# A change to a kernel

A Trainium2 kernel in Tile for eight cores. Each change is traced through the code before it is run; then its result is given, and at the end why.

## The inputs

From the reference program:

~~~python
D_MODEL = 1024
BATCH = 1
SEQ = 256
DEPTH = 1
GRID_W = 64
CTX_LEN = 256
N_HEADS = 8
N_KV_HEADS = 2
Q_PER_KV = N_HEADS // N_KV_HEADS
HEAD_DIM = 64
ATTN_WIDTH = N_HEADS * HEAD_DIM
KV_WIDTH = N_KV_HEADS * HEAD_DIM
WINDOW = 128
ATTN_BLOCK = 128
SGU_HEADS = 8
SGU_HEAD_DIM = 64
SGU_WIDTH = SGU_HEADS * SGU_HEAD_DIM
SGU_CHUNK = 128
MIX_WIDTH = ATTN_WIDTH + SGU_WIDTH
KV_START = ATTN_WIDTH
KV_END = ATTN_WIDTH + 2 * KV_WIDTH
IN_WIDTH = KV_END + 2 * SGU_WIDTH
N_EXPERTS = 32
TOP_K = 4
D_FF_EXPERT = 1024
SWIGLU_LIMIT = 7.0
SWIGLU_ALPHA = 1.702
MOE_BLOCK = 256
ROPE_THETA = 10000.0
EPS = 1e-6
N_MOD = 6
kernel_name = "hybrid_swa_sgu_moe_dit_block"
_drawn_inputs = setup_float32
def setup_float32(seed: int = 0) -> dict:
    key = jax.random.key(0)
    ks = jax.random.split(key, 27)
    f32 = jnp.float32
    def nrm(k, shape, scale):
        return jax.random.normal(k, shape, f32) * scale
    def gain(k, shape):
        return 1.0 + 0.02 * jax.random.normal(k, shape, f32)
    L = DEPTH
    return {
        "x": nrm(ks[0], (BATCH, SEQ, D_MODEL), 1.0),
        "c": nrm(ks[1], (BATCH, D_MODEL), 1.0),
        "ctx": nrm(ks[2], (BATCH, CTX_LEN, D_MODEL), 1.0),
        "c_ctx": nrm(ks[3], (D_MODEL,), 1.0),
        "w_ada": nrm(ks[4], (L, D_MODEL, N_MOD * D_MODEL), 0.5 * D_MODEL ** -0.5),
        "b_ada": nrm(ks[5], (L, N_MOD * D_MODEL), 0.02),
        "g_pre_mix": gain(ks[6], (L, D_MODEL)),
        "g_post_mix": gain(ks[7], (L, D_MODEL)),
        "g_pre_ffn": gain(ks[8], (L, D_MODEL)),
        "g_post_ffn": gain(ks[9], (L, D_MODEL)),
        "w_in": nrm(ks[10], (L, D_MODEL, IN_WIDTH), D_MODEL ** -0.5),
        "b_in": nrm(ks[11], (L, IN_WIDTH), 0.02),
        "attn_sink": nrm(ks[12], (L, N_HEADS), 0.5),
        "sgu_ln_g": gain(ks[13], (L, SGU_WIDTH)),
        "sgu_ln_b": nrm(ks[14], (L, SGU_WIDTH), 0.02),
        "sgu_w": nrm(ks[15], (L, SGU_HEADS, SGU_CHUNK, SGU_CHUNK), SGU_CHUNK ** -0.5),
        "sgu_b": gain(ks[16], (L, SGU_HEADS, SGU_CHUNK)),
        "g_attn_out": gain(ks[17], (L, ATTN_WIDTH)),
        "g_sgu_out": gain(ks[18], (L, SGU_WIDTH)),
        "w_out": nrm(ks[19], (L, MIX_WIDTH, D_MODEL), MIX_WIDTH ** -0.5),
        "b_out": nrm(ks[20], (L, D_MODEL), 0.02),
        "w_router": nrm(ks[21], (L, D_MODEL, N_EXPERTS), D_MODEL ** -0.5),
        "b_router": nrm(ks[22], (L, N_EXPERTS), 0.01),
        "w_gate_up": nrm(ks[23], (L, N_EXPERTS, D_MODEL, 2 * D_FF_EXPERT), D_MODEL ** -0.5),
        "b_gate_up": nrm(ks[24], (L, N_EXPERTS, 2 * D_FF_EXPERT), 0.02),
        "w_down": nrm(ks[25], (L, N_EXPERTS, D_FF_EXPERT, D_MODEL), D_FF_EXPERT ** -0.5),
        "b_down": nrm(ks[26], (L, N_EXPERTS, D_MODEL), 0.02),
    }
def setup_float32(seed=0):
    import zlib
    import numpy as np
    out = dict(_drawn_inputs(seed))
    spreads = {}
    factors = {'g_pre_mix': 3.45,
     'g_post_mix': 3.133,
     'g_post_ffn': 8.0,
     'attn_sink': 8.0,
     'sgu_ln_g': 5.034,
     'sgu_ln_b': 4.182,
     'sgu_b': 8.0,
     'g_attn_out': 6.46,
     'g_sgu_out': 4.519,
     'b_out': 4.286,
     'b_router': 3.298,
     'b_gate_up': 8.0,
     'b_down': 8.0}
    for name, (base, spread) in spreads.items():
        noise = np.random.default_rng([zlib.crc32(name.encode()), seed]).standard_normal(out[name].shape)
        drawn = base * np.exp(spread * noise) if base else spread * noise
        out[name] = jnp.asarray(drawn.astype(out[name].dtype))
    for name, factor in factors.items():
        out[name] = (out[name] * factor).astype(out[name].dtype)
    return out
def setup_inputs():
    return {k: jnp.asarray(v).astype(jnp.bfloat16) for k, v in setup_float32(0).items()}
~~~

## The kernel

This version passes the check below. Parts that the changes do not touch are left out, as marked.

~~~python
import numpy as np
import ml_dtypes
from contextlib import ExitStack
import concourse.bass as bass
import concourse.tile as tile
from concourse import mybir
BF = mybir.dt.bfloat16
F32 = mybir.dt.float32
F32R = mybir.dt.float32r
ACT = mybir.ActivationFunctionType
ALU = mybir.AluOpType
AX = mybir.AxisListType
ET = mybir.EngineType
PSUM = bass.MemoryType.PSUM
GROUPS = [list(range(8))]
# ... lines 16 to 52 left out
def bf_consts():
# ... lines 54 to 58 left out
    sel32 = (p[:, None] % 32 == p[None, :] % 32).astype(np.float32)
# ... lines 60 to 63 left out
def kernel(tc, ins, outs):
    nc = tc.nc
    out = outs[0]
    V, S, G, T = nc.vector, nc.scalar, nc.gpsimd, nc.tensor
# ... lines 68 to 71 left out
    with ExitStack() as es:
        cp = es.enter_context(tc.tile_pool(name="cp", bufs=1))
        wp = es.enter_context(tc.tile_pool(name="wp", bufs=1))
        es.enter_context(tc.manual_schedule(engines={ET.PE, ET.DVE, ET.Activation, ET.SP}))
        def wunit(name, dt=BF):
            return wp.tile([128, 4096 if dt is BF else 2048], dt, tag="w", bufs=NW, name=name)
        def W(shape, dt, name):
            return cp.tile(shape, dt, name=name)
# ... lines 80 to 82 left out
        nc.scalar.dma_start(crow[0:8, :], ins["c_ctx"][:].rearrange("(k p) -> k p", p=128))
        nc.scalar.dma_start(crow[8:16, :], ins["c"][0, :].rearrange("(k p) -> k p", p=128))
        S.activation(warm[:], warm[:], ACT.Tanh)
        wa_src = ins["w_ada"][0].rearrange("(k p) n -> p k n", p=128)
        wadaA = wunit("wadaA")[:, 0:2048].rearrange("p (k n) -> p k n", k=8)
        winst = []
        def wload(dst, src, depth=4):
            i = nc.sync.dma_start(dst, src)
            if len(winst) >= depth:
                tc.add_manual_dep(i.ins, winst[-depth].ins.name,
                                  mybir.DependencyInfo(mybir.DependencyClass.Sync, mybir.DependencyReason.DATA),
                                  reason="bound the loads in flight")
            winst.append(i)
        for m in range(2):
            wload(wadaA[:, 4 * m:4 * m + 4, :], wa_src[:, 4 * m:4 * m + 4, bass.ds(pid * 256, 256)], depth=3)
        xin = wunit("xin")[:].rearrange("p (t d) -> p t d", t=4)
        wload(xin[:, 0:2, :], ins["x"][0].rearrange("(t p) d -> p t d", p=128), depth=3)
        badar = W([1, 768], BF, "badar")
        nc.scalar.dma_start(badar[:, 0:256], ins["b_ada"][:, bass.ds(pid * 256, 256)])
        nc.scalar.dma_start(badar[:, 256:768], ins["b_ada"][:, bass.ds(2048 + pid * 512, 512)])
        vrow = W([1, 1953], BF, "vrow")
        nc.scalar.dma_start(vrow[:, 0:1792], ins["b_in"][:])
        rowsB = W([81, 128], BF, "rowsB")
        nc.scalar.dma_start(rowsB[0:8, :], ins["g_pre_mix"][0].rearrange("(q p) -> q p", p=128))
        win = wunit("win")[:, 0:2560].rearrange("p (k n) -> p k n", k=8)
        w_in = ins["w_in"][0].rearrange("(k p) n -> p k n", p=128)
        kvh = pid // 4
        offs = [pid * 64, 512 + kvh * 64, 640 + kvh * 64, 768 + pid * 64, 1280 + pid * 64]
        for i in range(5):
            wload(win[:, :, 64 * i:64 * i + 64], w_in[:, :, bass.ds(offs[i], 64)], depth=3)
        wload(xin[:, 2:4, :], ins["ctx"][0].rearrange("(t p) d -> p t d", p=128), depth=3)
# ... lines 114 to 117 left out
        rcb = W([32, 1285], BF, "rcb")
        nc.sync.dma_start(rcb[:], rc_d[:])
        wadaB = wunit("wadaB")[:].rearrange("p (k n) -> p k n", k=8)
        for m in range(4):
            wload(wadaB[:, 2 * m:2 * m + 2, :], wa_src[:, 2 * m:2 * m + 2, bass.ds(2048 + pid * 512, 512)], depth=3)
        mask = [bcst[:, 0:128], bcst[:, 128:256]]
        lstrict, iota, sel32b, bsel = (bcst[:, 128 * i:128 * i + 128] for i in (2, 3, 4, 5))
        identb = W([128, 128], BF, "identb")
        G.memset(identb[:], 1.0)
        G.affine_select(identb[:], identb[:], pattern=[[-1, 128]], compare_op=ALU.is_equal, fill=0.0, base=0, channel_multiplier=1)
        onesb = W([128, 512], BF, "onesb")
        V.memset(onesb[:], 1.0)
        hi4 = W([1, 4], BF, "hi4")
        V.memset(hi4[:], 0.0)
        V.memset(hi4[:, 0:2], 1.0)
        mh = W([128, 4], F32, "mh")
        V.memset(mh[:], -0.5)
        grow = W([32, 128], BF, "grow")
        V.memset(grow[:], 1.0)
        def gl_(dst, src):
            nc.gpsimd.dma_start(dst, src)
        gl_(vrow[:, 1792:1856], ins["sgu_ln_g"][:])
        gl_(vrow[:, 1856:1920], ins["sgu_ln_b"][:])
        gl_(vrow[:, 1920:1921], ins["attn_sink"][:])
        gl_(vrow[:, 1921:1953], ins["b_router"][:])
        wsg = W([128, 128], BF, "wsg")
# ... lines 144 to 147 left out
        colB = W([128, 81], F32, "colB")
        sel32 = W([128, 128], F32, "sel32")
        identf = W([128, 128], F32, "identf")
        bdn = W([4, 1024], BF, "bdn")
# ... lines 152 to 159 stand in the diff
        nc.sync.dma_start(grow[16:24, :], ins["g_pre_ffn"][0].rearrange("(j f) -> j f", f=128))
        nc.sync.dma_start(grow[24:32, :], ins["g_post_ffn"][0].rearrange("(j f) -> j f", f=128))
        nc.sync.dma_start(borow[:], ins["b_out"][0].rearrange("(j f) -> j f", f=256))
        nc.sync.dma_start(wrt[:], ins["w_router"][0].rearrange("(c p) e -> p c e", p=128))
        xv = ins["x"][0].rearrange("(t s i) d -> s t i d", t=2, s=8)
        for q in range(2):
            for half, off in ((0, 0), (64, 512)):
                for z in range(2):
                    r0 = off + 256 * q + 128 * z
                    wload(wov[q][half:half + 64, 2 * z:2 * z + 2, :],
                          ins["w_out"][0, r0:r0 + 128, :].rearrange("(h c) n -> c h n", c=64))
# ... lines 171 to 203 stand in the diff
                for k in range(8):
                    T.matmul(pmA[0:4, 0:256], cl[:, k, :], wadaA[:, k, :], start=False, stop=k == 7)
                V.tensor_copy(msA[:], pmA[0:4, 0:256])
                cc.remote_dma_broadcast_einops(mA_[:], msA[:], remote_sem=recv, repeat="R m (a f) -> S (R a) m f", sizes={"a": 2})
                cc.wait_inc(recv, 16, acquire=[mA_[:]])
            gl_(wsg[:], ins["sgu_w"][0, 0])
            gl_(rowsB[8:16, 0:64], ins["g_attn_out"][0].rearrange("(h c) -> h c", c=64))
# ... lines 211 to 390 stand in the diff
            gu = gl[:, :, 0:64]
            st = P_([128, 4], F32, "st")
            jk = P_([128, 64], BF, "jk")
# ... lines 394 to 405 stand in the diff
                for n in range(2):
# ... lines 407 to 414 stand in the diff
                mx = P_([128, 2], F32, "mx")
                nm = P_([128, 2], F32, "nm")
                Pm = [P_([128, 512], F32, f"P{n}") for n in range(2)]
                PT = [P_([128, 512], F32, f"PT{n}") for n in range(2)]
# ... lines 419 to 421 left out
                for n in range(2):
                    V.tensor_reduce(mx[:, n:n + 1], pss[n][:], axis=AX.X, op=ALU.max)
                    V.tensor_scalar(nm[:, n:n + 1], mx[:, n:n + 1], -0.125, nsink[:], op0=ALU.mult, op1=ALU.min)
                    S.activation(Pm[n][:], pss[n][:], ACT.Exp, bias=nm[:, n:n + 1], scale=0.125, accum_out=den[:, n:n + 1])
# ... lines 426 to 432 stand in the diff
                S.activation(den[:, 2 + n:3 + n], vb[:, 128:129], ACT.Exp, bias=nm[:, n:n + 1])
            ppt = [bank("ppt0"), bank("ppt1")]
# ... lines 435 to 460 stand in the diff
                m2 = P_([128, 2], F32, "m2")
                va = P_([128, 2], F32, "va")
                rv = P_([128, 2], F32, "rv")
                V.tensor_scalar_mul(mv[:], psa[:, 0:4], 1.0 / 512)
                V.tensor_mul(m2[:], mv[:, 0:2], mv[:, 0:2])
                V.tensor_sub(va[:], mv[:, 2:4], m2[:])
                V.tensor_scalar(va[:], va[:], 0.0, EPS, op0=ALU.max, op1=ALU.add)
                G.tensor_tensor(rv[:], va[:], mh[:, 0:2], op=ALU.pow)
                po = [bank("po0"), bank("po1")]
                def pv(n):
                    for j in range(4):
# ... lines 472 to 477 stand in the diff
                V.tensor_tensor(vn[:], vn[:], vb[:, 0:64].unsqueeze(1).to_broadcast([128, 2, 64]), op=ALU.mult)
                V.tensor_tensor(vn[:], vn[:], vb[:, 64:128].unsqueeze(1).to_broadcast([128, 2, 64]), op=ALU.add)
                pv(1)
                for n in range(2):
                    S.mul(osend[:, n, 0:64], po[n][:, 0:64], rd[:, n:n + 1])
                pmx = bank("pmx")
                T.matmul(pmx[:, 0:128], wsT[:], vn[:].rearrange("p t c -> p (t c)"), start=True, stop=True)
# ... lines 485 to 494 stand in the diff
                        o = 256 * (a % 2) + 128 * hf
                        T.matmul(pmod[a // 2][:, o:o + 128], modsel[:, 2 * a + hf, :], mod[:], start=True, stop=True)
                pbo = bank("pbo")
# ... lines 498 to 505 stand in the diff
                BO = P_([128, 512], F32, "BO")
                S.copy(BO[:], pbo[:])
                cc.wait_inc(recv, 16, acquire=[orecv[:]])
            gcat = colB[:, 8:16]
            pon = bank("pon")
            for h in range(8):
                T.transpose(pon[:, 32 * h:32 * h + 32], orecv[:, h, :], identf[0:32, 0:32])
# ... lines 513 to 518 left out
            onl = P_([128, 8, 32], BF, "onl")
            V.tensor_tensor(onT[:], pon[:, 0:256].rearrange("p (h t) -> p h t", h=8), gcat.unsqueeze(2).to_broadcast([128, 8, 32]), op=ALU.mult)
            V.tensor_copy(onh[:], onT[:])
            V.tensor_sub(onl[:], onT[:], onh[:])
            pmix = [bank("pmixa"), bank("pmixs")]
            pso = bank("pso")
            def mixmm(hl, w):
                for h in range(8):
                    for q in range(2):
                        for j in range(4):
                            T.matmul(pmix[q][32 * j:32 * j + 32, 0:256], w[64 * q:64 * q + 64, h, :],
# ... lines 530 to 545 stand in the diff
            sqj = P_([128, 256], F32, "sqj")
            def sumsq(src, name):
                s1 = P_([128, 1], F32, name + "s")
                V.scalar_tensor_tensor(sqj[:], src[:], 1.0, src[:], op0=ALU.mult, op1=ALU.mult, accum_out=s1[:])
                pr = bank(name + "p")
                return s1, pr
            def rnorm(s1, pr, name):
                T.matmul(pr[:, 0:1], sel32[:], s1[:], start=True, stop=True)
                s2 = P_([128, 1], F32, name + "m")
                V.tensor_scalar(s2[:], pr[:, 0:1], 1.0 / 1024, EPS, op0=ALU.mult, op1=ALU.add)
                r = P_([128, 1], F32, name + "r")
                G.tensor_tensor(r[:], s2[:], mh[:, 0:1], op=ALU.pow)
                return r
            mA = P_([128, 256], F32, "mA")
# ... lines 560 to 586 stand in the diff
                T.transpose(phT[:, 128 * h:128 * h + 128], xS[:, 128 * h:128 * h + 128], identf[:])
            r2 = rnorm(s1, pr, "n2")
            S.copy(hTh[:], phv)
            cbl = P_([32, 32], F32, "cbl")
            V.tensor_add(cbl[:], pcl[0:32, 0:32], vb[0:32, 129:161])
# ... lines 592 to 594 left out
            for i, w in enumerate((hTh, hTl)):
                for j in range(4):
                    for h in range(2):
                        T.matmul(plg[0:32, 0:32], w[:, h, 32 * j:32 * j + 32], wrt[:, 2 * j + h, :],
# ... lines 599 to 606 left out
            with tc.collective(replica_groups=GROUPS, shared_outs=[hall[:], gall_[:]], sems=1) as cc:
                (recv,) = cc.sems
                V.scalar_tensor_tensor(h2b[:], xS[:], r2[:], SH2[:], op0=ALU.mult, op1=ALU.add)
                for j in range(4):
                    cc.remote_dma_broadcast_einops(hall[:, :, 256 * j:256 * j + 256], h2b[32 * j:32 * j + 32, :], remote_sem=recv,
                                                   repeat="R (t i) f -> S (R i) t f", sizes={"t": 2})
                V.scalar_tensor_tensor(lg[:], plg[0:32, 0:32], r2[0:32, :], cbl[:], op0=ALU.mult, op1=ALU.add)
                V.max(v8[:], lg[:])
                V.tensor_scalar_mul(nv[:], v8[:, 0:1], -1.0)
                S.activation(ex[:], lg[:], ACT.Exp, bias=nv[:])
                V.scalar_tensor_tensor(gm[:], lg[:], v8[:, 3:4], ex[:], op0=ALU.is_ge, op1=ALU.mult, accum_out=gs[:])
                V.reciprocal(gs[:], gs[:])
# ... lines 619 to 624 stand in the diff
            def bank(name, dt=F32, n=512):
                return pw_.tile([128, n], dt, tag="b", bufs=4, name=name)
            def M_(shape, dt, name, bufs=1):
                return mp.tile(shape, dt, name=name, bufs=bufs)
# ... lines 629 to 639 left out
            T.matmul(pp0[:, 4:8], onesb[:, 0:128], mk[:, 0, :], start=True, stop=False)
# ... lines 641 to 646 left out
            for e in range(4):
                for t in range(2):
                    V.tensor_scalar(oh[:, t, e, :], iota, pos[:, t, e:e + 1], mkf[:, t, e:e + 1], op0=ALU.is_equal, op1=ALU.mult)
                    G.tensor_scalar(og[:, t, e, :], iota, pos[:, t, e:e + 1], go[:, t, e:e + 1], op0=ALU.is_equal, op1=ALU.mult)
            def gather(e):
                xg = M_([128, 8, C], BF, "xg", 2)
                for q in range(2):
# ... lines 654 to 658 left out
                    (V.tensor_copy if q == 0 else S.copy)(xg[:, 4 * q:4 * q + 4, :], pxg[:].rearrange("p (k n) -> p k n", k=4))
# ... lines 660 to 663 left out
            for e in range(4):
                act = M_([128, 8, C], BF, "act", 2)
                for q in range(4):
                    pgu = bank(f"pgu{e}{q}")
                    half, sub = q // 2, q % 2
                    for gu_ in range(2):
                        for f in range(2):
                            col = 256 * sub + 128 * f
                            o = 256 * gu_ + 128 * f
                            for k in range(8):
                                T.matmul(pgu[:, o:o + 128], wgu[e][2 * half + gu_][:, k, col:col + 128], xg[:, k, :], start=k == 0, stop=k == 7)
                    gc = M_([128, 2, C], F32, "gc", 2)
                    uc = M_([128, 2, C], F32, "uc", 2)
                    for f in range(2):
                        bc = 16 + 16 * e + 2 * q + f
                        V.tensor_scalar(gc[:, f, :], pgu[:, 128 * f:128 * f + 128], colB[:, bc:bc + 1], 7.0, op0=ALU.add, op1=ALU.min)
                        V.tensor_scalar(uc[:, f, :], pgu[:, 256 + 128 * f:256 + 128 * f + 128], colB[:, bc + 8:bc + 9], 7.0, op0=ALU.add, op1=ALU.min)
                    th = M_([128, 2, C], F32, "th", 2)
                    S.activation(th[:], gc[:], ACT.Tanh, scale=0.851)
                    V.tensor_scalar(uc[:], uc[:], -7.0, 1.0, op0=ALU.max, op1=ALU.add)
                    V.scalar_tensor_tensor(gc[:], gc[:], 0.5, uc[:], op0=ALU.mult, op1=ALU.mult)
                    V.scalar_tensor_tensor(act[:, 2 * q:2 * q + 2, :], th[:], 1.0, gc[:], op0=ALU.add, op1=ALU.mult)
                    if e == 0 and q == 1:
                        pgt = bank("pgt", BF, 1024)
                        for t in range(2):
                            T.transpose(pgt[0:4, 128 * t:128 * t + 128], gob[:, t, :], identb[:])
                        S.copy(gT[:], pgt[0:4, 0:256])
                        for ee in range(4):
                            pt = bank(f"psT{ee}", BF, 1024)
                            for t in range(2):
                                T.transpose(pt[:, 128 * t:128 * t + 128], og[:, t, ee, :], identb[:])
                            S.copy(sT[:, ee, :], pt[:, 0:256])
# ... lines 696 to 715 left out
            with tc.collective(replica_groups=GROUPS, shared_outs=[yr[:]], sems=1) as cc:
                (recv,) = cc.sems
                cc.remote_dma_broadcast_einops(yr[:], yb[:], remote_sem=recv, rearrange="R (S i) t f -> S (t i) R f")
                cc.wait_inc(recv, 16, acquire=[yr[:]])
# ... lines 720 to 743 left out
            with tc.collective(replica_groups=GROUPS, shared_outs=[oall[:]], sems=1) as cc:
                (recv,) = cc.sems
                cc.remote_dma_broadcast_einops(oall[:], fsend[:], remote_sem=recv, repeat="R (t i) f -> S (R i) t f", sizes={"t": 2})
                cc.wait_inc(recv, 16, acquire=[oall[:]])
            nc.sync.dma_start(out[0].rearrange("(t p) d -> p t d", p=128), oall[:])
~~~

## The check

Each version is built for the chip and then run in the instruction-level simulator with its race detector on. The run must end, and the outputs must be finite and agree with the reference within bounds. A version can fail by a data race, a semaphore race, a deadlock, NaN or inf, wrong values, a read of memory that it has not written, or a refusal by the build. The simulator fills memory that was never written with NaN and refuses most reads of bytes that still belong to an earlier tile. Tile gives a tile its slot at its first write; tiles of one tag take their slots in the order in which the code first writes them, while other ready work may be reordered; a deadlock over slots is found when the kernel is built.

## Change 1, to the kernel above

~~~diff
--- before.py
+++ after.py
@@ -152,8 +152,7 @@
         wrt = W([128, 8, 32], BF, "wrt")
         xown = W([32, 1024], BF, "xown")
         borow = W([4, 256], BF, "borow")
-        xT = [wunit("xT0", F32R)[:].rearrange("p (k n) -> p k n", k=4), wunit("xT1", F32R)[:].rearrange("p (k n) -> p k n", k=4)]
-        wsc = [wunit(f"wsc{i}", F32R)[:, 0:1920].rearrange("p (k n) -> p k n", k=3) for i in range(3)]
+        hh = [wunit(f"hh{m}")[:].rearrange("p (v k n) -> p v k n", v=2, k=8) for m in range(2)]
         wo = [wunit("wo0"), wunit("wo1")]
         wov = [w[:].rearrange("p (h n) -> p h n", h=4) for w in wo]
         nc.sync.dma_start(grow[0:8, :], ins["g_post_mix"][0].rearrange("(j f) -> j f", f=128))
@@ -171,33 +170,46 @@
         for t in range(2):
             nc.sync.dma_start(xown[16 * t:16 * t + 16, :], xv[bass.ds(pid, 1), t, :, :].rearrange("o i d -> (o i) d"))
         nc.sync.dma_start(bdn[:], ins["b_down"][0])
-        with tc.tile_pool(name="pp", bufs=1) as pp, \
-                tc.tile_pool(name="ps", bufs=1, space=PSUM) as ps:
-            def bank(name, dt=F32, n=512):
-                return ps.tile([128, n], dt, tag="b", bufs=7, name=name)
-            def P_(shape, dt, name):
-                return pp.tile(shape, dt, name=name)
+        pes = ExitStack()
+        pp = pes.enter_context(tc.tile_pool(name="pp", bufs=1))
+        def P_(shape, dt, name):
+            return pp.tile(shape, dt, name=name)
+        pj = P_([128, 2, 320], F32, "pj")
+        pjc = P_([128, 2, 128], F32, "pjc")
+        uvp = P_([128, 2, 192], F32, "uvp")
+        cbx = P_([128, 448], F32, "cbx")
+        cbc = cbx[:, 320:448]
+        rc = P_([32, 1285], F32, "rc")
+        cl = P_([128, 8, 4], BF, "cl")
+        rstd = P_([128, 4], F32, "rstd")
+        msB = P_([4, 512], F32, "msB")
+        mB_ = P_([32, 4, 128], F32, "mB_")
+        wsT = P_([128, 128], F32, "wsT")
+        jk2v = P_([128, 2, 64], F32, "jk2v")
+        vb = P_([128, 161], F32, "vb")
+        with tc.tile_pool(name="psA", bufs=1, space=PSUM) as ps:
+            def small(name, dt=F32, n=512):
+                return ps.tile([128, n], dt, tag="s", bufs=1, name=name)
             pdum = ps.tile([128, 512], F32, name="pdum")
             def keep_warm(n):
                 for _ in range(n):
                     T.matmul(pdum[:], onesb[:, 0:128], onesb[:], start=True, stop=True)
             keep_warm(5)
             V.tensor_copy(identf[:], identb[:])
-            pc = bank("pc", BF, 1024)
+            pc = small("pc", BF, 1024)
             T.transpose(pc[:, 0:16], crow[:], identb[0:16, 0:16])
-            keep_warm(4)
+            keep_warm(3)
             th_c = P_([128, 16], F32, "th_c")
             sg = P_([128, 16], F32, "sg")
             S.activation(th_c[:], pc[:, 0:16], ACT.Tanh, scale=0.5)
             V.tensor_scalar(sg[:], th_c[:], 0.5, 0.5, op0=ALU.mult, op1=ALU.add)
             V.tensor_mul(sg[:], sg[:], pc[:, 0:16])
-            cl = P_([128, 8, 4], BF, "cl")
             sgv = sg[:].rearrange("p (m k) -> p k m", m=2)
             V.tensor_copy(cl[:, :, 0:2], sgv)
             V.tensor_sub(cl[:, :, 2:4], sgv, cl[:, :, 0:2])
             msA = P_([4, 256], F32, "msA")
             mA_ = P_([16, 4, 128], F32, "mA_")
-            pmA = bank("pmA")
+            pmA = small("pmA")
             with tc.collective(replica_groups=GROUPS, shared_outs=[mA_[:]], sems=1) as cc:
                 (recv,) = cc.sems
                 T.matmul(pmA[0:4, 0:256], hi4[:], badar[:, 0:256], start=True, stop=False)
@@ -211,180 +223,183 @@
             gl_(rowsB[8:16, 64:128], ins["g_sgu_out"][0].rearrange("(h c) -> h c", c=64))
             gl_(rowsB[80:81, :], ins["sgu_b"][0])
             gl_(rowsB[16:80, :], ins["b_gate_up"][0].rearrange("e (c p) -> (e c) p", p=128))
-            pB = bank("pB", BF, 1024)
+            pB = small("pB", BF, 1024)
             T.transpose(pB[:, 0:8], rowsB[0:8, :], identb[0:8, 0:8])
             gpre = P_([128, 8], F32, "gpre")
             V.tensor_copy(gpre[:], pB[:, 0:8])
             sq = P_([128, 1024], BF, "sq")
             ss = P_([128, 4], F32, "ss")
             rst = P_([128, 4], F32, "rst")
-            rstd = P_([128, 4], F32, "rstd")
-            def xtrans(t):
-                pt = bank(f"pt{t}", BF, 1024)
-                for k in range(8):
-                    T.transpose(pt[:, 128 * k:128 * k + 128], xin[:, t, 128 * k:128 * k + 128], identb[:])
-                return pt
-            def xcopy(t, pt, eng):
-                for q in range(2):
-                    (V.tensor_copy if eng[q] == 0 else S.copy)(xT[q][:, :, 128 * t:128 * t + 128],
-                                                               pt[:, 512 * q:512 * q + 512].rearrange("p (k n) -> p k n", k=4))
+            xTb = P_([128, 8, 256], BF, "xTb")
+            def xtrans(m):
+                pt = ps.tile([128, 2048], BF, tag="x", bufs=2, name=f"pt{m}")
+                for t in range(2):
+                    for k in range(8):
+                        o = 1024 * t + 128 * k
+                        T.transpose(pt[:, o:o + 128], xin[:, 2 * m + t, 128 * k:128 * k + 128], identb[:])
+                return pt[:].rearrange("p (t k n) -> p t k n", t=2, k=8)
             def xsq(t):
                 S.activation(sq[:], xin[:, t, :], ACT.Square, accum_out=ss[:, t:t + 1])
             def rs_(t0):
                 V.tensor_scalar(rst[:, t0:t0 + 2], ss[:, t0:t0 + 2], 1.0 / 1024, EPS, op0=ALU.mult, op1=ALU.add)
                 G.tensor_tensor(rstd[:, t0:t0 + 2], rst[:, t0:t0 + 2], mh[:, 0:2], op=ALU.pow)
+            ptx = xtrans(0)
             for t in range(2):
-                pt = xtrans(t)
-                xcopy(t, pt, (0, 0))
+                for q in range(2):
+                    V.tensor_copy(xTb[:, 4 * q:4 * q + 4, 128 * t:128 * t + 128], ptx[:, t, 4 * q:4 * q + 4, :])
                 xsq(t)
             rs_(0)
-            rc = P_([32, 1285], F32, "rc")
             brow = P_([1, 320], BF, "brow")
             for i in range(5):
                 G.tensor_copy(brow[:, 64 * i:64 * i + 64], vrow[:, bass.ds(offs[i], 64)])
-            G.tensor_copy(rc[:], rcb[:])
             modsel = rc[:, 0:1024].rearrange("p (a n) -> p a n", a=8)
             cselx, cselc, onesr = rc[0:4, 1024:1152], rc[0:4, 1152:1280], rc[:, 1280:1281]
             sel4 = rc[:, 1281:1285]
             keep_warm(5)
-            pmT = bank("pmT")
+            pmT = small("pmT")
             pmv = pmT[:, 0:32].rearrange("p (m a k) -> p m a k", m=2, a=2)
             for m in range(2):
                 for hl in range(2):
                     T.matmul(pmT[:, 16 * m:16 * m + 16], mA_[:, 2 * hl + m, :], identf[0:16, 0:16], start=hl == 0, stop=hl == 1)
+            keep_warm(3)
             aS = P_([128, 2, 8], F32, "aS")
             sh4 = P_([128, 8, 4], BF, "sh4")
             for m in (1, 0):
                 V.scalar_tensor_tensor(aS[:, m, :], pmv[:, m, 1, :], 1.0, gpre[:], op0=ALU.add, op1=ALU.mult)
             shv = pmv[:, :, 0, :].rearrange("p m k -> p k m")
-            V.tensor_copy(sh4[:, :, 0:2], shv)
-            V.tensor_sub(sh4[:, :, 2:4], shv, sh4[:, :, 0:2])
-            pq = [bank("pq0"), bank("pq1")]
-            pqc = bank("pqc")
-            pc4 = bank("pc4")
+            pq = [ps.tile([128, 512], F32, name=f"pq{t}") for t in range(2)]
             c4 = P_([4, 320], F32, "c4")
-            cbx = P_([128, 448], F32, "cbx")
-            cbc = cbx[:, 320:448]
-            pj = P_([128, 2, 320], F32, "pj")
-            pjc = P_([128, 2, 128], F32, "pjc")
-            uvp = P_([128, 2, 192], F32, "uvp")
-            cbl2 = P_([128, 2, 64], F32, "cbl2")
-            jk2v = P_([128, 2, 64], F32, "jk2v")
-            ptc = {}
-            keep_warm(3)
+            def hl_x(k):
+                if k % 2:
+                    S.mul(hh[0][:, 0, k, :], xTb[:, k, :], aS[:, 1, k:k + 1])
+                else:
+                    V.tensor_scalar_mul(hh[0][:, 0, k, :], xTb[:, k, :], aS[:, 1, k:k + 1])
+                V.scalar_tensor_tensor(hh[0][:, 1, k, :], xTb[:, k, :], aS[:, 1, k:k + 1], hh[0][:, 0, k, :], op0=ALU.mult, op1=ALU.subtract)
+            def hl_c(k):
+                v = [hh[1][:, i, k, :].rearrange("p (t n) -> p t n", t=2) for i in range(2)]
+                S.mul(v[0], ptc[:, :, k, :], aS[:, 0, k:k + 1])
+                V.scalar_tensor_tensor(v[1], ptc[:, :, k, :], aS[:, 0, k:k + 1], v[0], op0=ALU.mult, op1=ALU.subtract)
+            def proj(m, k):
+                for t in range(2):
+                    o = pq[t][:, 0:320] if m == 0 else pq[t][:, 320:448]
+                    w = win[:, k, :] if m == 0 else win[:, k, 64:192]
+                    for v in range(2):
+                        T.matmul(o, hh[m][:, v, k, 128 * t:128 * t + 128], w, start=k == 0 and v == 0, stop=k == 7 and v == 1)
             for k in range(8):
-                T.matmul(pc4[0:4, 0:320], sh4[:, k, :], win[:, k, :], start=k == 0, stop=k == 7)
-            def xproj(k):
-                w = wsc[k // 3][:, k % 3, :]
-                for t in range(2):
-                    xk = xT[k // 4][:, k % 4, 128 * t:128 * t + 128]
-                    if k == 0:
-                        T.matmul(pq[t][:, 0:320], xk, w[:, 0:320], start=True, stop=False)
-                    T.matmul(pq[t][:, 0:128], xk, w[:, 512:640], start=False, stop=False)
-                    if k > 0:
-                        T.matmul(pq[t][:, 0:320], xk, w[:, 0:320], start=False, stop=k == 7)
-            for k in range(8):
-                w = wsc[k // 3][:, k % 3, :]
-                wf = w.bitcast(F32)
-                if k in (1, 2, 4, 5, 7):
-                    S.mul(w[:, 0:320], win[:, k, :], aS[:, 1, k:k + 1])
-                else:
-                    V.tensor_scalar_mul(w[:, 0:320], win[:, k, :], aS[:, 1, k:k + 1])
-                S.mul(w[:, 320:448], win[:, k, 64:192], aS[:, 0, k:k + 1])
-                V.scalar_tensor_tensor(w[:, 512:640], win[:, k, 0:128], aS[:, 1, k:k + 1], wf[:, 0:128], op0=ALU.mult, op1=ALU.subtract)
-                V.scalar_tensor_tensor(w[:, 448:512], win[:, k, 64:128], aS[:, 0, k:k + 1], wf[:, 320:384], op0=ALU.mult, op1=ALU.subtract)
-                if k == 1:
+                hl_x(k)
+                proj(0, k)
+                if k == 3:
+                    for t in (2, 3):
+                        xsq(t)
+                    V.tensor_copy(sh4[:, :, 0:2], shv)
+                    V.tensor_sub(sh4[:, :, 2:4], shv, sh4[:, :, 0:2])
+                    ptc = xtrans(1)
+                if k == 4:
+                    pc4 = small("pc4")
+                    for kk in range(8):
+                        T.matmul(pc4[0:4, 0:320], sh4[:, kk, :], win[:, kk, :], start=kk == 0, stop=kk == 7)
+                if k == 5:
+                    G.tensor_copy(rc[:, 1024:1285], rcb[:, 1024:1285])
                     S.copy(c4[:], pc4[0:4, 0:320])
-                xproj(k)
-                if k in (2, 3):
-                    ptc[k] = xtrans(k)
-                if k == 4:
-                    pcb = bank("pcb")
+                if k == 6:
+                    pcb = small("pcb")
                     T.matmul(pcb[:, 0:320], cselc, c4[:], start=True, stop=False)
                     T.matmul(pcb[:, 0:320], onesb[0:1, 0:128], brow[:], start=False, stop=True)
                     T.matmul(pcb[:, 320:448], cselx, c4[:, 64:192], start=True, stop=False)
                     T.matmul(pcb[:, 320:448], onesb[0:1, 0:128], brow[:, 64:192], start=False, stop=True)
-            for t in (2, 3):
-                xcopy(t, ptc[t], (0, 1))
-            S.copy(cbx[:], pcb[:, 0:448])
+            rs_(2)
+            G.tensor_copy(rc[:, 0:1024], rcb[:, 0:1024])
+            for k in range(8):
+                hl_c(k)
+                proj(1, k)
+                if k == 1:
+                    S.copy(cbx[:], pcb[:, 0:448])
+            pw = small("pw", BF, 1024)
+            T.transpose(pw[:, 0:128], wsg[:], identb[:])
+            T.transpose(pw[:, 128:209], rowsB[:], identb[0:81, 0:81])
             for t in range(2):
                 V.scalar_tensor_tensor(pj[:, t, 0:128], pq[t][:, 0:128], rstd[:, t:t + 1], cbx[:, 0:128], op0=ALU.mult, op1=ALU.add)
-            xsq(2)
+                S.mul(uvp[:, t, :], pq[t][:, 128:320], rstd[:, t:t + 1])
             for t in range(2):
-                S.mul(uvp[:, t, :], pq[t][:, 128:320], rstd[:, t:t + 1])
-            xsq(3)
-            pqcv = pqc[:, 0:384].rearrange("p (t n) -> p t n", t=2)
-            for t in range(2):
-                for k in range(8):
-                    T.matmul(pqcv[:, t, :], xT[k // 4][:, k % 4, 128 * (t + 2):128 * (t + 2) + 128], wsc[k // 3][:, k % 3, 320:512], start=k == 0, stop=k == 7)
-            uv = pj[:, :, 192:320]
-            G.tensor_tensor(uv, uvp[:, :, 64:192], cbx[:, 192:320].unsqueeze(1).to_broadcast([128, 2, 128]), op=ALU.add)
-            g1 = P_([128, 2, 128], F32, "g1")
-            gl = P_([128, 2, 128], F32, "gl")
-            G.tensor_tensor(g1[:], uv, uv, op=ALU.mult)
-            G.tensor_scalar(g1[:], g1[:], 0.044715, 1.0, op0=ALU.mult, op1=ALU.add)
-            G.tensor_tensor(g1[:], g1[:], uv, op=ALU.mult)
-            G.tensor_tensor(pj[:, :, 128:192], uvp[:, :, 0:64], cbx[:, 128:192].unsqueeze(1).to_broadcast([128, 2, 64]), op=ALU.add)
-            wgu, wdn = [], []
-            for e in range(4):
-                us = []
-                for c0 in (0, 1024, 512, 1536):
-                    t = wunit(f"gu{e}_{c0}")
-                    v = t[:].rearrange("p (k n) -> p k n", k=8)
-                    src = ins["w_gate_up"][0, e, :, c0:c0 + 512].rearrange("(k p) n -> p k n", p=128)
-                    st_ = 2
-                    for k in range(0, 8, st_):
-                        wload(v[:, k:k + st_, :], src[:, k:k + st_, :])
-                    us.append(v)
-                wgu.append(us)
-                ds_ = []
-                for q in range(2):
-                    t = wunit(f"dn{e}_{q}")
-                    v = t[:].rearrange("p (k n) -> p k n", k=4)
-                    src = ins["w_down"][0, e, 512 * q:512 * q + 512, :].rearrange("(k p) n -> p k n", p=128)
-                    st_ = 1
-                    for k in range(0, 4, st_):
-                        wload(v[:, k:k + st_, :], src[:, k:k + st_, :])
-                    ds_.append(v)
-                wdn.append(ds_)
+                V.scalar_tensor_tensor(pjc[:, t, :], pq[t][:, 320:448], rstd[:, 2 + t:3 + t], cbc[:], op0=ALU.mult, op1=ALU.add)
+            S.copy(wsT[:], pw[:, 0:128])
+            S.copy(colB[:], pw[:, 128:209])
+        wgu, wdn = [], []
+        for e in range(4):
+            us = []
+            for c0 in (0, 1024, 512, 1536):
+                t = wunit(f"gu{e}_{c0}")
+                v = t[:].rearrange("p (k n) -> p k n", k=8)
+                src = ins["w_gate_up"][0, e, :, c0:c0 + 512].rearrange("(k p) n -> p k n", p=128)
+                st_ = 2
+                for k in range(0, 8, st_):
+                    wload(v[:, k:k + st_, :], src[:, k:k + st_, :])
+                us.append(v)
+            wgu.append(us)
+            ds_ = []
+            for q in range(2):
+                t = wunit(f"dn{e}_{q}")
+                v = t[:].rearrange("p (k n) -> p k n", k=4)
+                src = ins["w_down"][0, e, 512 * q:512 * q + 512, :].rearrange("(k p) n -> p k n", p=128)
+                st_ = 1
+                for k in range(0, 4, st_):
+                    wload(v[:, k:k + st_, :], src[:, k:k + st_, :])
+                ds_.append(v)
+            wdn.append(ds_)
+        with tc.tile_pool(name="ps", bufs=1, space=PSUM) as ps:
+            def bank(name, dt=F32, n=512):
+                return ps.tile([128, n], dt, tag="b", bufs=7, name=name)
+            pdum = ps.tile([128, 512], F32, name="pdumb")
             COS, SIN = rope[:, 0], rope[:, 1]
             ra = P_([128, 2, 128], F32, "ra")
             rb = P_([128, 2, 128], F32, "rb")
+            uv = pj[:, :, 192:320]
+            g1 = P_([128, 2, 128], F32, "g1")
+            gl = P_([128, 2, 128], F32, "gl")
             for t in range(2):
-                V.tensor_tensor(ra[:, t, :].rearrange("p (g n) -> p g n", g=2), pj[:, t, 0:128].rearrange("p (g n) -> p g n", g=2),
-                                COS[:, t, :].unsqueeze(1).to_broadcast([128, 2, 64]), op=ALU.mult)
+                E_ = V if t == 0 else G
+                E_.tensor_tensor(ra[:, t, :].rearrange("p (g n) -> p g n", g=2), pj[:, t, 0:128].rearrange("p (g n) -> p g n", g=2),
+                                 COS[:, t, :].unsqueeze(1).to_broadcast([128, 2, 64]), op=ALU.mult)
                 xs = pj[:, t, 0:128].rearrange("p (g a s f) -> p g a s f", g=2, a=2, s=2)
                 bs = rb[:, t, :].rearrange("p (g a s f) -> p g a s f", g=2, a=2, s=2)
                 sn = SIN[:, t, :].rearrange("p (a s f) -> p a s f", a=2, s=2)
                 for s_ in range(2):
                     V.tensor_tensor(bs[:, :, :, s_, :], xs[:, :, :, 1 - s_, :],
                                     sn[:, :, s_, :].unsqueeze(1).to_broadcast([128, 2, 2, 16]), op=ALU.mult)
-                V.tensor_add(ra[:, t, :], ra[:, t, :], rb[:, t, :])
-            rs_(2)
+                V.tensor_tensor(ra[:, t, :], ra[:, t, :], rb[:, t, :], op=ALU.add)
+            G.tensor_tensor(uv, uvp[:, :, 64:192], cbx[:, 192:320].unsqueeze(1).to_broadcast([128, 2, 128]), op=ALU.add)
+            G.tensor_tensor(g1[:], uv, uv, op=ALU.mult)
+            G.tensor_scalar(g1[:], g1[:], 0.044715, 1.0, op0=ALU.mult, op1=ALU.add)
+            G.tensor_tensor(g1[:], g1[:], uv, op=ALU.mult)
+            G.tensor_tensor(pj[:, :, 128:192], uvp[:, :, 0:64], cbx[:, 128:192].unsqueeze(1).to_broadcast([128, 2, 64]), op=ALU.add)
+            pmB = bank("pmB")
             pqT = bank("pqT")
             pkT = bank("pkT")
             pvb = bank("pvb")
-            T.matmul(pvb[:, 0:161], onesb[0:1, 0:128], vrow[:, 1792:1953], start=True, stop=True)
-            vb = P_([128, 161], F32, "vb")
-            S.copy(vb[:], pvb[:, 0:161])
+            qT = P_([64, 256], F32, "qT")
+            kT = P_([64, 512], F32, "kT")
+            nsink = P_([128, 1], F32, "nsink")
+            with tc.collective(replica_groups=GROUPS, shared_outs=[mB_[:]], sems=1) as cc:
+                (recv,) = cc.sems
+                T.matmul(pvb[:, 0:161], onesb[0:1, 0:128], vrow[:, 1792:1953], start=True, stop=True)
+                T.matmul(pmB[0:4, :], hi4[:], badar[:, 256:768], start=True, stop=False)
+                for k in range(8):
+                    T.matmul(pmB[0:4, :], cl[:, k, :], wadaB[:, k, :], start=False, stop=k == 7)
+                S.copy(vb[:], pvb[:, 0:161])
+                S.copy(msB[:], pmB[0:4, :])
+                V.tensor_scalar_mul(nsink[:], vb[:, 128:129], -1.0)
+                cc.remote_dma_broadcast_einops(mB_[:], msB[:], remote_sem=recv, repeat="R m (a f) -> S (R a) m f", sizes={"a": 4})
+                cc.wait_inc(recv, 16, acquire=[mB_[:]])
             for t in range(2):
-                V.scalar_tensor_tensor(cbl2[:, t, :], pqcv[:, t, 128:192], rstd[:, 2 + t:3 + t], cbc[:, 0:64], op0=ALU.mult, op1=ALU.add)
-                V.scalar_tensor_tensor(pjc[:, t, 0:64], pqcv[:, t, 0:64], rstd[:, 2 + t:3 + t], cbl2[:, t, :], op0=ALU.mult, op1=ALU.add)
+                T.transpose(pkT[0:64, 256 + 128 * t:256 + 128 * t + 128], pjc[:, t, 0:64], identf[:])
             for t in range(2):
                 T.transpose(pqT[0:64, 128 * t:128 * t + 128], ra[:, t, 0:64], identf[:])
                 T.transpose(pkT[0:64, 128 * t:128 * t + 128], ra[:, t, 64:128], identf[:])
-            for t in range(2):
-                T.transpose(pkT[0:64, 256 + 128 * t:256 + 128 * t + 128], pjc[:, t, 0:64], identf[:])
-            qT = P_([64, 256], F32, "qT")
-            kT = P_([64, 512], F32, "kT")
+            S.copy(kT[:, 256:512], pkT[0:64, 256:512])
             S.copy(qT[:], pqT[0:64, 0:256])
-            S.copy(kT[:, 0:256], pkT[0:64, 0:256])
-            V.tensor_copy(kT[:, 256:512], pkT[0:64, 256:512])
-            for t in range(2):
-                V.scalar_tensor_tensor(pjc[:, t, 64:128], pqcv[:, t, 64:128], rstd[:, 2 + t:3 + t], cbc[:, 64:128], op0=ALU.mult, op1=ALU.add)
-            nsink = P_([128, 1], F32, "nsink")
+            V.tensor_copy(kT[:, 0:256], pkT[0:64, 0:256])
+            keep_warm(2)
             S.activation(g1[:], g1[:], ACT.Tanh, scale=0.7978845608028654)
-            V.tensor_scalar_mul(nsink[:], vb[:, 128:129], -1.0)
             V.tensor_scalar(g1[:], g1[:], 0.5, 0.5, op0=ALU.mult, op1=ALU.add)
             V.tensor_mul(gl[:], g1[:], uv)
             gv = gl[:, :, 64:128]
@@ -394,12 +409,6 @@
             osend = P_([128, 2, 128], F32, "osend")
             orecv = P_([32, 8, 128], F32, "orecv")
             sall = P_([32, 128], F32, "sall")
-            msB = P_([4, 512], F32, "msB")
-            mB_ = P_([32, 4, 128], F32, "mB_")
-            pmB = bank("pmB")
-            def modB(ks):
-                for k in ks:
-                    T.matmul(pmB[0:4, :], cl[:, k, :], wadaB[:, k, :], start=False, stop=k == 7)
             with tc.collective(replica_groups=GROUPS, shared_outs=[sall[:]], sems=1) as cc:
                 (recv,) = cc.sems
                 pss = [bank("pss0"), bank("pss1")]
@@ -407,8 +416,7 @@
                     T.matmul(pss[n][:], qT[:, 128 * n:128 * n + 128], kT[:], start=True, stop=False)
                     mo = 128 if n == 0 else 0
                     T.matmul(pss[n][:, mo:mo + 128], identb[:], mask[n], start=False, stop=True)
-                T.matmul(pmB[0:4, :], hi4[:], badar[:, 256:768], start=True, stop=False)
-                modB((0, 1, 2))
+                keep_warm(4)
                 for t in range(2):
                     S.activation(jk[:], gv[:, t, :], ACT.Copy, accum_out=st[:, t:t + 1])
                     V.scalar_tensor_tensor(jk2v[:, t, :], gv[:, t, :], 1.0, gv[:, t, :], op0=ALU.mult, op1=ALU.mult, accum_out=st[:, 2 + t:3 + t])
@@ -426,7 +434,7 @@
                     if n == 0:
                         T.transpose(pst[0:4, 0:128], st[:], identf[:])
                         S.copy(st4[:], pst[0:4, 0:128])
-                        modB((3, 4))
+                        keep_warm(2)
                 cc.remote_dma_broadcast_einops(sall[:], st4[:], remote_sem=recv, repeat="R p f -> S (R p) f")
                 cc.wait_inc(recv, 16, acquire=[sall[:]])
             for n in range(2):
@@ -435,26 +443,15 @@
             for j in range(4):
                 T.transpose(ppt[0][:, 128 * j:128 * j + 128], Pm[0][:, 128 * j:128 * j + 128], identf[:])
             V.tensor_copy(PT[0][:], ppt[0][:])
-            modB((5, 6, 7))
+            keep_warm(2)
             for j in range(4):
                 T.transpose(ppt[1][:, 128 * j:128 * j + 128], Pm[1][:, 128 * j:128 * j + 128], identf[:])
             S.copy(PT[1][:], ppt[1][:])
-            with tc.collective(replica_groups=GROUPS, shared_outs=[mB_[:]], sems=1) as cc:
-                (recv,) = cc.sems
-                V.tensor_copy(msB[:], pmB[0:4, :])
-                cc.remote_dma_broadcast_einops(mB_[:], msB[:], remote_sem=recv, repeat="R m (a f) -> S (R a) m f", sizes={"a": 4})
-                cc.wait_inc(recv, 16, acquire=[mB_[:]])
             with tc.collective(replica_groups=GROUPS, shared_outs=[orecv[:]], sems=1) as cc:
                 (recv,) = cc.sems
-                pw = bank("pw", BF, 1024)
-                T.transpose(pw[:, 0:128], wsg[:], identb[:])
-                T.transpose(pw[:, 128:209], rowsB[:], identb[0:81, 0:81])
                 rd = P_([128, 2], F32, "rd")
                 V.tensor_add(rd[:], den[:, 0:2], den[:, 2:4])
                 V.reciprocal(rd[:], rd[:])
-                wsT = P_([128, 128], F32, "wsT")
-                S.copy(wsT[:], pw[:, 0:128])
-                S.copy(colB[:], pw[:, 128:209])
                 psa = bank("psa")
                 T.matmul(psa[:, 0:4], sall[:], sel4, start=True, stop=True)
                 mv = P_([128, 4], F32, "mv")
@@ -472,6 +469,10 @@
                         vv = pj[:, j, 128:192] if j < 2 else pjc[:, j - 2, 64:128]
                         T.matmul(po[n][:, 0:64], PT[n][:, 128 * j:128 * j + 128], vv, start=j == 0, stop=j == 3)
                 pv(0)
+                mod = P_([32, 128], F32, "mod")
+                V.tensor_add(mod[:], mB_[:, 1, :], mB_[:, 3, :])
+                V.scalar_tensor_tensor(mod[:], mod[:], onesr, grow[:], op0=ALU.add, op1=ALU.mult)
+                V.tensor_copy(sel32[:], sel32b)
                 vn = P_([128, 2, 64], F32, "vn")
                 for t in range(2):
                     V.tensor_scalar(vn[:, t, :], gv[:, t, :], mv[:, t:t + 1], rv[:, t:t + 1], op0=ALU.subtract, op1=ALU.mult)
@@ -485,10 +486,6 @@
                 V.scalar_tensor_tensor(osend[:, :, 64:128], pmx[:, 0:128].rearrange("p (t c) -> p t c", t=2), colB[:, 80:81], gu,
                                        op0=ALU.add, op1=ALU.mult)
                 cc.remote_dma_broadcast_einops(orecv[:], osend[:], remote_sem=recv, rearrange="R (S i) t f -> S (t i) R f")
-                mod = P_([32, 128], F32, "mod")
-                V.tensor_add(mod[:], mB_[:, 1, :], mB_[:, 3, :])
-                V.scalar_tensor_tensor(mod[:], mod[:], onesr, grow[:], op0=ALU.add, op1=ALU.mult)
-                V.tensor_copy(sel32[:], sel32b)
                 pmod = [bank("pmod0"), bank("pmod1")]
                 def modrow(a):
                     for hf in range(2):
@@ -498,8 +495,8 @@
                 T.matmul(pbo[:, 0:256], bsel[0:4, :], borow[:], start=True, stop=True)
                 for j in range(4):
                     T.matmul(pbo[32 * j:32 * j + 32, 256:512], identb[0:32, 0:32], xown[:, 256 * j:256 * j + 256], start=True, stop=True, tile_position=(0, 32 * j))
-                for a in range(4):
-                    modrow(a)
+                modrow(0)
+                modrow(1)
                 A1 = P_([128, 256], F32, "A1")
                 SH2 = P_([128, 256], F32, "SH2")
                 SC2 = P_([128, 256], F32, "SC2")
@@ -530,16 +527,32 @@
                                      wov[h // 4][64 * q:64 * q + 64, h % 4, 256 * j:256 * j + 256],
                                      start=(h == 0 and hl == 0), stop=(h == 7 and hl == 1), tile_position=(64 * q, 32 * j))
             mixmm(0, onh)
+            mixmm(1, onl)
+            ps2 = bank("ps2")
+            for hl in range(2):
+                T.matmul(ps2[:, 0:32], mB_[:, 2 * hl + 1, :], identf[0:32, 0:32], start=hl == 0, stop=hl == 1)
+            s2h = P_([128, 8, 32], BF, "s2h")
+            s2l = P_([128, 8, 32], BF, "s2l")
+            s2f = P_([128, 8], F32, "s2f")
+            V.tensor_copy(s2f[:], ps2[:, 8:16])
+            s2v = s2f[:].unsqueeze(2).to_broadcast([128, 8, 32])
+            V.tensor_copy(s2h[:], s2v)
+            V.tensor_sub(s2l[:], s2v, s2h[:])
+            pcl = bank("pcl")
+            for i in range(16):
+                w = s2h if i < 8 else s2l
+                T.matmul(pcl[0:32, 0:32], w[:, i % 8, :], wrt[:, i % 8, :], start=i == 0, stop=i == 15)
             T.matmul(pso[:, 0:2], sel32[0:32, :], so[:], start=True, stop=True)
             sob = P_([128, 2], F32, "sob")
             V.tensor_scalar(sob[:], pso[:, 0:2], 1.0 / 512, EPS, op0=ALU.mult, op1=ALU.add)
             ro = P_([128, 2], F32, "ro")
             G.tensor_tensor(ro[:], sob[:], mh[:, 0:2], op=ALU.pow)
+            modrow(2)
+            modrow(3)
             S.copy(A1[:], pmod[0][:, 0:256])
             S.copy(SH2[:], pmod[0][:, 256:512])
             S.copy(SC2[:], pmod[1][:, 0:256])
             S.copy(A2[:], pmod[1][:, 256:512])
-            mixmm(1, onl)
             mix = P_([128, 256], F32, "mix")
             V.scalar_tensor_tensor(mix[:], pmix[0][:, 0:256], ro[:, 0:1], BO[:, 0:256], op0=ALU.mult, op1=ALU.add)
             V.scalar_tensor_tensor(mix[:], pmix[1][:, 0:256], ro[:, 1:2], mix[:], op0=ALU.mult, op1=ALU.add)
@@ -560,27 +573,12 @@
             s1, pr = sumsq(mix, "n1")
             V.tensor_mul(mA[:], mix[:], A1[:])
             r1 = rnorm(s1, pr, "n1")
-            ps2 = bank("ps2")
-            for hl in range(2):
-                T.matmul(ps2[:, 0:32], mB_[:, 2 * hl + 1, :], identf[0:32, 0:32], start=hl == 0, stop=hl == 1)
-            s2h = P_([128, 8, 32], BF, "s2h")
-            s2l = P_([128, 8, 32], BF, "s2l")
-            s2f = P_([128, 8], F32, "s2f")
-            V.tensor_copy(s2f[:], ps2[:, 8:16])
-            s2v = s2f[:].unsqueeze(2).to_broadcast([128, 8, 32])
-            V.tensor_copy(s2h[:], s2v)
-            V.tensor_sub(s2l[:], s2v, s2h[:])
-            pcl = bank("pcl")
-            for i in range(16):
-                w = s2h if i < 8 else s2l
-                T.matmul(pcl[0:32, 0:32], w[:, i % 8, :], wrt[:, i % 8, :], start=i == 0, stop=i == 15)
             V.scalar_tensor_tensor(xmid[:], mA[:], r1[:], BO[:, 256:512], op0=ALU.mult, op1=ALU.add)
             xS = P_([128, 256], F32, "xS")
             phT = bank("phT")
             hTh = P_([128, 2, 128], BF, "hTh")
             hTl = P_([128, 2, 128], BF, "hTl")
             phv = phT[:, 0:256].rearrange("p (h t) -> p h t", h=2)
-            keep_warm(3)
             V.tensor_mul(xS[:], xmid[:], SC2[:])
             s1, pr = sumsq(xmid, "n2")
             for h in range(2):
@@ -619,6 +617,7 @@
                 V.tensor_scalar_mul(gsend[:], gm[:], gs[:])
                 cc.remote_dma_broadcast_einops(gall_[:], gsend[:], remote_sem=recv, repeat="R (t i) f -> S (R i) t f", sizes={"t": 2})
                 cc.wait_inc(recv, 80, acquire=[hall[:], gall_[:]])
+        pes.close()
         with tc.tile_pool(name="mp", bufs=1) as mp, \
                 tc.tile_pool(name="py", bufs=1, space=PSUM) as py, \
                 tc.tile_pool(name="pw", bufs=1, space=PSUM) as pw_:
~~~

### Trace

1. The diff, hunk by hunk.
- `xT0/xT1` and `wsc0..2` (five units of tag "w") become `hh0`, `hh1` (two).
- Pool `pp` is opened by `pes`. Eighteen tiles move to its top. PSUM splits into `psA` (tag "s" bufs 1, tag "x" bufs 2, `pdum`, `pq0`, `pq1`) and later `ps` (tag "b" bufs 7, `pdumb`).
- The projection is rewritten: `xTb`, `hl_x`, `hl_c`, `proj`; `pjc` comes from one operation; `rc` is filled in two parts.
- The `pw` transposes move up, and the expert loads go between the PSUM pools.
- The rope multiply for t=1 goes to GpSimd. The `mB_` collective moves ahead of the `sall` one.
- `modB` becomes `keep_warm`; `mod` moves up; `modrow(2)`, `modrow(3)`, `ps2`, `pcl` and `mixmm(1, onl)` are reordered.
- `pes.close()` precedes pool `mp`.

2. PSUM space. In `psA`, "s" takes 1 bank and `pdum` 1. `pt` is 2048 bf16 = 4096 bytes = 2 banks, twice, so 4. `pq0`, `pq1` take 2. The sum is exactly 8. In `ps` there are 7 + 1 = 8, and `psA` has closed by then. It fits.

3. Can the single "s" slot deadlock? It cannot if each tile's last reader precedes the next tile's first write in the code. `pc` ends at the `sg` multiply, before `pmA`. `pmA` ends at the `msA` copy, before `pB`. `pB` ends at `gpre`, before `pmT`. `pmT` has late readers: `V.tensor_copy(sh4[:, :, 0:2], shv)` and the subtract stand at k==3, and `pc4` first writes at k==4. `pc4` ends with `S.copy(c4[:], ...)` at k==5, and `pcb` starts at k==6. `pcb` ends with `S.copy(cbx[:], ...)` at k==1 of the second loop, and `pw` comes after that loop. No reader stands behind the write waiting for it.

4. Projection indices. A unit has 4096 bf16 = 2·8·256, so the `(v k n)` view is exact. For k=0, `hl_x` writes hh[0][:,0,0,:] on VectorE, then the residual `xTb*aS - hi` at v=1. For k=1 ScalarE writes the high part and VectorE reads it. `proj(0,0)` uses columns 128t..128t+127 with `win[:, 0, :]`, 320 wide. At k=7 v=1, stop is set.

5. Do the two groups of one `pq` bank spoil each other? Columns 0:320 finish at k=7 of the first loop; the start into 320:448 comes in the second loop. The Trainium skill's PSUM page says `first_mm` clears bits over the bank but not data. The first group has nothing left to accumulate, so its sums survive. `pcb` finishes 0:320 before starting 320:448, and `pmT` finishes m=0 before m=1.

6. The two-bank tile: `ptc[:, :, k, :]` is [128,2,128] with a step of 1024 bf16 = one bank. Each transpose writes 128 columns inside one bank. The skill's advanced page allows one instruction to read several PSUM banks. The vector operation takes one PSUM input (`ptc`) and one SBUF input (`v[0]`), which is legal. Both outputs are in SBUF. ScalarE and VectorE reads of these banks are ordered by Tile's bank tracking, and by `v[0]`.

7. Math. `crow[0:8]` is `c_ctx`, so m=0 is context: `hl_c` uses `aS[:, 0]` and `hl_x` uses `aS[:, 1]`. Context columns 64:192 are k and v; `cbx[:, 320:448]` holds their bias from `cselx`. `pjc` multiplies by `rstd[:, 2 + t]`, written by `rs_(2)` after `xsq(2)` and `xsq(3)` at k==3. For x, `rs_(0)` writes columns 0:2. The sum (hi+lo)·w·rstd + bias is the earlier formula, with the scale moved from weights to activations.

8. Who writes `rc` before its reads? Columns 1024:1285 are copied at k==5, before `pcb` at k==6 reads 1024:1280 and before later reads of `onesr` (1280) and `sel4` (1281:1285). Columns 0:1024 are copied before `modrow`. `brow` is written before `pcb`. The `rowsB` loads (8:16, 16:80, 80:81) precede the `pw` transpose of all 81 rows; 0:8 was loaded at the start. Every byte has its writer.

9. The "w" units. First writes: wadaA, xin, win, wadaB, wo0, wo1, hh0, hh1, then 24 expert units. Expert loads may wait for `wadaB`, whose matmuls come later on TensorE. Do those need anything behind the blocked SP queue? They need `cl`, `badar` and `wadaB`, all issued earlier; the next printed SP work is the final store. No cycle. NW is set in left-out lines.

10. GpSimd rope: `ra`, `pj` and `COS` take no PSUM operand; the vector add reads `ra` after it. `pj[:, 1, 0:128]` was written by VectorE in `psA`.

11. The moved collective. `msB` is written by `S.copy` from `pmB`; the send layout and count of 16 are unchanged. `mB_` has its own bytes in `pp`. `wait_inc(... acquire=[mB_[:]])` precedes `mod` and `ps2`.

12. "b" slots. First-write order from the printed lines: pvb, pmB, pkT, pqT, pss0, pss1, pst (its declaration is left out), ppt0, ppt1, psa, po0, po1, pmx, pbo, pmod0, pon, pmixa, pmixs, ps2, pcl, pso, pmod1. Under strict rotation pmod1 takes pmod0's slot, and pmod0's readers `S.copy(A1)` and `S.copy(SH2)` stand after `modrow(2)`. Does ScalarE wait on pmod1 first? A1 and SH2 need only `modrow(0)` and `modrow(1)`; SC2 comes after. TensorE merely waits. With a free pool, pmod0, pmixa, pmixs, pcl and pso are five live, leaving room. The tail (n1p, phT, n2p, plg) finds released banks; pcl stays until `cbl`, which needs r2 from n2p, another slot.

13. Closures and names: `keep_warm` reads `pdum` when called, so after rebinding it writes `pdumb`, and no call falls between the pools. `cl`, `vb`, `wsT`, `msB`, `mB_` are each declared once. `pes.close()` comes after `ps` closes and before `mp` opens. SBUF growth is `xTb` 4096 bytes less `cbl2` 512, so 3584; the total cannot be formed from the printed lines.

14. Weighing: no fault was followed to a failure. The riskiest new access is the single "s" slot with `pmT` read as late as k==3, closed by `pc4` first writing at k==4. The remaining doubt is SBUF space. The forecast is that the version passes.

Verdict before the run: it passes the check (chance of passing: 83 in 100).

### Result

The version passed the check.

## Why change 1 passed

A near version read memory that it had not written, or went out of bounds:

~~~text
concourse.bass_interp.WorkerFailure: Worker process crashed during simulation: 1 (exit code 1), 2 (exit code 1), 3 (exit code 1), 4 (exit code 1), 5 (exit code 1), 6 (exit code 1), 7 (exit code 1), 8 (exit code 1)
Worker 1 raised RuntimeError: Attempt to read data for sbuf tensor rc_200 (id: 43) accessed memory that's uninitialized
(The other workers' errors are in this exception's `raised`, and on stderr.)
~~~

From that version to this one:

~~~diff
--- before.py
+++ after.py
@@ -300,4 +300,5 @@
                         T.matmul(pc4[0:4, 0:320], sh4[:, kk, :], win[:, kk, :], start=kk == 0, stop=kk == 7)
                 if k == 5:
+                    G.tensor_copy(rc[:, 1024:1285], rcb[:, 1024:1285])
                     S.copy(c4[:], pc4[0:4, 0:320])
                 if k == 6:
~~~

The change splits the single `G.tensor_copy(rc[:], rcb[:])` into two column copies, so each range of `rc` must be filled before its own first reader. The tight one is the tail: `cselx` and `cselc` are `rc[0:4, 1024:1280]`, `onesr` is column 1280, and `sel4` is 1281:1285. At k == 5 `G.tensor_copy(rc[:, 1024:1285], rcb[:, 1024:1285])` writes all 261 of them. At k == 6 `T.matmul(pcb[:, 0:320], cselc, c4[:], start=True, stop=False)` is the first to read any of them (1152:1280), and Tile orders that read behind the write. The remaining columns, 0:1024, are copied after `rs_(2)`, well before `modrow` reads `modsel`.

The near version differs by that one line alone. Its run stopped with "Attempt to read data for sbuf tensor rc_200 ... uninitialized". No other printed line writes columns 1024:1285, so the bytes stayed unwritten. The message does not name the reading instruction; the `cselc` matmul at k == 6 is likely, as the first reader in the code. The deciding rule comes from the checker and the message: most reads of never-written memory are refused, this one of `rc` among them. No run shows the chip's behaviour (not run).

The trace in hindsight. The forecast was right. Step 8 decided it: it names the k == 5 copy as the writer of 1024:1285 ahead of the k == 6 reads, which is what the near run tests. Step 14 ranks the single "s" slot as riskiest instead.

Step 1 is false in "Eighteen tiles move to its top": the printed block has 12 tiles, pj, pjc, uvp, cbx, rc, cl, rstd, msB, mB_, wsT, jk2v and vb; `cbc` is a view. Nothing rests on that count.

Step 12 is false in "`cbl`, which needs r2 from n2p": `V.tensor_add(cbl[:], pcl[0:32, 0:32], vb[0:32, 129:161])` reads only `pcl` and `vb`. It merely stands after `rnorm(s1, pr, "n2")` in the code, and `r2` enters later, in `h2b` and `lg`. The slot of `pcl` is still released at `cbl`, so the step's conclusion stands.

Step 9 left NW open, step 12 had `pst` declared in left-out lines, and step 13 could not total SBUF. The pass settles that the build found space and no slot deadlock.

To carry over. When one whole-tile copy is split into column ranges, list every view cut from that tile and check that the copy covering its columns stands before the view's first reader.
